# Transformer trunk of sparse attention, gated linear attention, LRU and squared-ReLU MLP

A Trainium2 kernel in Tile, and a series of changes to it. Each change is traced through the code, then its result is given.

For each layer, `plan` lists weight units of 256 rows by 512 columns and one, gz, of 2048 rows by 64 columns, and `ensure` loads them in list order through four `raw` slots and splits each into an F32R `hi` and `lo` tile with seven slots per tag. `form_a` and `form_b` multiply the units other than gz with the split, transposed activations on TensorE, three matmuls per product, and accumulate in PSUM tiles of tag `acc`, which callbacks evacuate on ScalarE and VectorE. The generators `compress`, `nsa`, `gla` and `lru` are queued in `self.bg`, and `pump` interleaves their instructions with the weight passes. In `nsa`, step `j` of group pair `c` treats heads 8c + 2j and 8c + 2j + 1, which share the key-value group 2c + j // 2, and the queries are divided by the head's slope so that one distance table serves all heads. Tile orders every reader after its writer and returns a slot once the last access to its tile, read or write, is done.

## The inputs

The reference program's inputs, by name, type and shape:

~~~text
x: float32 [1, 256, 2048]
p: float32 [2, 1, 256, 256]
norm_mix_pre: float32 [2, 2048]
w_in: float32 [2, 2048, 5696]
nsa_cmp_w: float32 [2, 2, 2048, 64]
nsa_cmp_pe: float32 [2, 2, 32, 64]
lru_conv_w: float32 [2, 4, 512]
lru_conv_b: float32 [2, 512]
lru_wa: float32 [2, 8, 64, 64]
lru_ba: float32 [2, 512]
lru_wi: float32 [2, 8, 64, 64]
lru_bi: float32 [2, 512]
lru_lambda: float32 [2, 512]
gla_w_gate2: float32 [2, 16, 512]
gla_b_gate: float32 [2, 512]
gla_norm: float32 [2, 512]
w_out: float32 [2, 2048, 2048]
norm_mix_post: float32 [2, 2048]
norm_mlp_pre: float32 [2, 2048]
w_up: float32 [2, 2048, 8192]
w_down: float32 [2, 8192, 2048]
norm_mlp_post: float32 [2, 2048]
w_ple_gate: float32 [2, 2048, 2048]
w_ple: float32 [2, 256, 2048]
~~~

## The kernel

This version passes the check below. Parts that the changes do not touch are left out, as marked.

~~~python
import math
from contextlib import ExitStack
import numpy as np
import concourse.bass as bass
import concourse.tile as tile
from concourse import mybir
from concourse._compat import with_exitstack
F32 = mybir.dt.float32
F32R = mybir.dt.float32r
U32 = mybir.dt.uint32
AF = mybir.ActivationFunctionType
ALU = mybir.AluOpType
AX = mybir.AxisListType
PSUM = bass.MemoryType.PSUM
P = 128
D = 2048
T = 256
DIN = 5696
DFF = 8192
NH = 16
PLE = 256
EPS = 1e-6
NEG = -1e30
Q0, KC0, VC0, KS0, VS0, KW0, VW0 = 0, 1024, 1280, 1536, 1792, 2048, 2304
G0, LX0, LY0, GQ0, GK0, GV0, GR0, Z0 = 2560, 2608, 3120, 3632, 4144, 4656, 5168, 5680
NBUF = 7
GRP = 4
RATE = 1.05
C_D, C_DC, C_SL, C_SLC, C_RV, C_GM, C_SM = 0, 256, 288, 352, 384, 386, 514
C_ID = C_END = 770
def consts():
    c = np.zeros((P, C_END + P), np.float32)
    p = np.arange(P)
    slope = np.exp2(np.float32(-8.0) * np.arange(1, NH + 1, dtype=np.float32) / np.float32(NH)).astype(np.float32)
    c[:, C_ID:C_ID + P] = np.eye(P)
    c[:, C_D:C_D + 128] = p[None, :] - p[:, None] - 128
    c[:, C_D + 128:C_D + 256] = np.where(p[None, :] <= p[:, None], p[None, :] - p[:, None], NEG)
    for hf in range(2):
        t = p + 128 * hf
        d = t[:, None] - (16 * np.arange(15)[None, :] + 31)
        c[:, C_DC + 16 * hf:C_DC + 16 * hf + 15] = np.where(d >= 0, -d, NEG)
        c[:, C_DC + 16 * hf + 15] = 2 * NEG
        c[:, C_RV + hf] = (t >= 31)
    for cc in range(2):
        for f in range(4):
            for hf in range(2):
                for x in range(2):
                    sl = slope[8 * cc + 2 * f + x]
                    c[:, C_SL + (cc * 4 + f) * 8 + hf * 4 + x * 2:C_SL + (cc * 4 + f) * 8 + hf * 4 + x * 2 + 2] = sl
                    c[:, C_SLC + cc * 16 + hf * 8 + f * 2 + x] = sl
    c[:, C_GM:C_GM + P] = (p[:, None] <= p[None, :]) & (p[:, None] // 64 == p[None, :] // 64)
    c[:, C_SM:C_SM + 256] = (np.arange(256) % 64 != 0)[None, :]
    return c, slope
class Unit:
    def __init__(self, dmas):
        self.dmas = dmas
class UT:
    def __init__(self, hi, lo):
        self.hi = [t.rearrange("p (k t) -> p k t", k=4) for t in hi]
        self.lo = [t.rearrange("p (k t) -> p k t", k=4) for t in lo]
    def get(self, kt, t0=0, t1=T):
        return self.hi[kt // 4][:, kt % 4, t0:t1], self.lo[kt // 4][:, kt % 4, t0:t1]
class Trunk:
    def __init__(self, ctx, tc, a, depth, dbg=None):
        self.tc, self.nc, self.a, self.depth, self.dbg = tc, tc.nc, a, depth, dbg
        self.n = 0
        pool = lambda name, **k: ctx.enter_context(tc.tile_pool(name=name, bufs=1, **k))
# ... lines 68 to 70 left out
        self.stream = []
        self.loaded = []
        self.bg = []
        self.nrm = [None, None]
        self.par = []
        self.credit = 0.0
    def nm(self, s):
        self.n += 1
        return f"{s}{self.n}"
    def st(self, shape, tag, bufs, dt=F32):
        return self.sb.tile(shape, dt, tag=tag, bufs=bufs, name=self.nm(tag))
    def unit(self, dt=F32):
        return self.st([P, 1024], "u", 26, dt)
    def t2(self, dt=F32):
        return self.st([P, 512], "t2", 9, dt)
    def sm(self, w=8):
        return self.st([P, w], f"sm{w}", 16 if w <= 8 else 8)
    def acc(self):
        return self.ps.tile([P, 512], F32, tag="acc", bufs=4, name=self.nm("acc"))
    def sc(self):
        return self.ps.tile([P, 512], F32, tag="sc", bufs=2, name=self.nm("sc"))
    def tr(self):
        return self.ps.tile([P, 512], F32, tag="tr", bufs=2, name=self.nm("tr"))
    def dma(self, dst, src):
        self.nc.sync.dma_start(dst, src)
    def split(self, hi, lo, src):
        self.nc.scalar.copy(hi, src)
        self.nc.vector.tensor_sub(lo, src, hi.bitcast(F32))
    def tt(self, out, a, b, op=ALU.mult):
        self.nc.vector.tensor_tensor(out, a, b, op=op)
    def stt(self, out, a, s, b, op0=ALU.mult, op1=ALU.add):
        self.nc.vector.scalar_tensor_tensor(out, a, s, b, op0=op0, op1=op1)
    def ts(self, out, a, s1, s2=None, op0=ALU.mult, op1=ALU.add):
        if s2 is None:
            self.nc.vector.tensor_scalar(out, a, s1, None, op0=op0)
        else:
            self.nc.vector.tensor_scalar(out, a, s1, s2, op0=op0, op1=op1)
    def actf(self, out, a, f, **k):
        self.nc.scalar.activation(out, a, f, **k)
    def mm(self, out, l, r, start, stop):
        self.nc.tensor.matmul(out, l, r, start=start, stop=stop, skip_group_check=True)
    def cst(self):
        nc = self.nc
        self.c = self.sb.tile([P, C_END], F32, name="cst")
        self.id_ = self.sb.tile([P, P], F32, name="ident")
        self.dma(self.id_, self.a["cst"][:, C_ID:C_ID + P])
        self.ident = self.id_
        self.mhalf = self.sb.tile([P, 8], F32, name="mhalf")
        nc.gpsimd.memset(self.mhalf, -0.5)
    def cst2(self):
        nc, c = self.nc, self.c
        self.dma(c, self.a["cst"][:, 0:C_END])
        self.idr = self.sb.tile([P, P], F32R, name="idr")
        nc.vector.tensor_copy(self.idr, self.ident)
        self.dr = self.sb.tile([P, 288], F32R, name="dr")
        nc.vector.tensor_copy(self.dr, c[:, C_D:C_D + 288])
    def ensure(self, i):
        nc = self.nc
        while len(self.loaded) <= min(i, len(self.stream) - 1):
            u = self.stream[len(self.loaded)]
            raw = self.st([P, 1024], "raw", 4)
            hi = self.st([P, 1024], "hi", NBUF, F32R)
            lo = self.st([P, 1024], "lo", NBUF, F32R)
            for dst, src in u.dmas:
                self.dma(dst(raw), src)
            self.split(hi, lo, raw)
            self.loaded.append((hi, lo))
    def pump(self, us):
        self.credit = min(self.credit + us * RATE, 4.0)
        while self.credit > 0 and self.bg:
            g = self.bg[0]
            try:
                self.credit -= next(g)
                if len(self.bg) > 1 and g in self.par:
                    self.bg.append(self.bg.pop(0))
            except StopIteration:
                self.bg.pop(0)
        if not self.bg:
            self.credit = 0.0
    def drain(self, gen):
        while gen in self.bg:
            try:
                next(self.bg[0])
            except StopIteration:
                self.bg.pop(0)
    def form_a(self, base, nu, k0, ut, evac, grp=1):
        accs = [self.acc(), self.acc()]
        self.ensure(base)
        for g in range(0, nu, grp):
            us = range(g, min(nu, g + grp))
            for hf in range(2):
                for u in us:
                    self.ensure(base + u)
                    hi, lo = self.loaded[base + u]
                    for k in range(2):
                        kt = k0 + 2 * u + k
                        uh, ul = ut.get(kt, hf * 128, hf * 128 + 128)
                        wh, wl = hi[:, k * 512:k * 512 + 512], lo[:, k * 512:k * 512 + 512]
                        last = u == nu - 1 and k == 1
                        self.mm(accs[hf], uh, wh, u == 0 and k == 0, False)
                        self.mm(accs[hf], uh, wl, False, False)
                        self.mm(accs[hf], ul, wh, False, last)
                    if hf:
                        self.ensure(base + u + NBUF)
                    self.pump(0.72)
                if g + grp >= nu:
                    evac(hf, accs[hf])
    def form_b(self, base, nu, ut, evac, halves=False):
        accs = [self.acc(), self.acc()]
        self.ensure(base)
        def step(u, t0, t1):
            hi, lo = self.loaded[base + u]
            for k in range(2):
                uh, ul = ut.get(2 * u + k, t0, t1)
                first = u == 0 and k == 0
                last = u == nu - 1 and k == 1
                for f in range(4):
                    o = accs[f // 2][:, (f % 2) * 256 + t0:(f % 2) * 256 + t1]
                    w = slice(k * 512 + f * 128, k * 512 + f * 128 + 128)
                    self.mm(o, hi[:, w], uh, first and f % 2 == 0 and t0 == 0, False)
                    self.mm(o, hi[:, w], ul, False, False)
                    self.mm(o, lo[:, w], uh, False, last)
        if halves:
            for g in range(0, nu, GRP):
                us = range(g, min(nu, g + GRP))
                for hf in range(2):
                    for u in us:
                        self.ensure(base + u)
                        step(u, hf * 128, hf * 128 + 128)
                        if hf:
                            self.ensure(base + u + NBUF)
                        self.pump(0.72)
        else:
            for u in range(nu):
                self.ensure(base + u)
                step(u, 0, T)
                self.ensure(base + u + NBUF)
                self.pump(1.45)
        for b in range(2):
            evac(b, accs[b])
    def var(self, ss, out, eps=EPS):
        s = self.sm()
        self.nc.vector.reduce_sum(s[:, 0:1], ss, axis=AX.X)
        self.ts(out, s[:, 0:1], 1.0 / D, eps)
    def rstd(self, ss, eps=EPS, keep=None):
        s = self.sm() if keep is None else keep
        self.var(ss, s[:, 0:1], eps)
        self.nc.gpsimd.tensor_tensor(s[:, 1:2], s[:, 0:1], self.mhalf[:, 0:1], op=ALU.pow)
        return s[:, 1:2]
    def sumsq(self, src, dst):
        j = self.t2()
        self.actf(j, src, AF.Square, accum_out=dst)
    def to_t(self, src, n, hf, ut):
        b = self.tr()
        for k in range(4):
            self.nc.tensor.transpose(b[:, k * 128:k * 128 + 128], src[:, k * 128:k * 128 + 128], self.ident)
        bv = b.rearrange("p (k t) -> p k t", k=4)
        sl = slice(hf * 128, hf * 128 + 128)
        self.split(ut.hi[n][:, :, sl], ut.lo[n][:, :, sl], bv)
    def new_ut(self, n=4):
        return UT([self.unit(F32R) for _ in range(n)], [self.unit(F32R) for _ in range(n)])
    def gain(self, name, i):
        g = [self.unit(), self.unit()]
        for k in range(2):
            self.dma(g[k], self.a[name][i, k * 1024:k * 1024 + 1024].partition_broadcast(P))
        return g
    @staticmethod
    def col(units, n):
        return units[n // 2][:, (n % 2) * 512:(n % 2) * 512 + 512]
    def pre_norm(self, hf, hg, ss, ut):
        self.nrm[hf] = self.st([P, 4], "nrm", 4)
        r = self.rstd(ss, keep=self.nrm[hf])
        for n in range(4):
            c = self.col(hg, n)
            self.ts(c, c, r)
            self.to_t(c, n, hf, ut)
    def plan(self):
        a = self.a
        s = self.stream
        self.base = {}
        def add(key, units):
            self.base[key] = len(s)
            s.extend(units)
        def std(w, r0, c0, n=8):
            return [Unit([(lambda x: x.rearrange("p (k n) -> p k n", k=2),
                           w[r0 + u * 256:r0 + u * 256 + 256, c0:c0 + 512].rearrange("(k p) n -> p k n", p=P))])
                    for u in range(n)]
        def two(w, c0, c1):
            def half(u, c, x):
                return (lambda t: t.rearrange("p (k n) -> p k n", k=2)[:, :, x * 256:x * 256 + 256],
                        w[u * 256:u * 256 + 256, c:c + 256].rearrange("(k p) n -> p k n", p=P))
            return [Unit([half(u, c0, 0), half(u, c1, 1)]) for u in range(8)]
        for i in range(self.depth):
            w = a["w_in"][i]
            add((i, "v"), two(w, VS0, VW0))
            gz = lambda c, n: w[:, c:c + n].rearrange("(k p) n -> p k n", p=P)
            add((i, "gz"), [Unit([(lambda x: x.rearrange("p (k n) -> p k n", k=16)[:, :, 0:16], gz(Z0, 16)),
                                  (lambda x: x.rearrange("p (k n) -> p k n", k=16)[:, :, 16:64], gz(G0, 48))])])
            add((i, "c"), std(w, 0, KC0))
            add((i, "k"), two(w, KS0, KW0))
            for c in range(2):
                add((i, "q", c), std(w, 0, 512 * c))
            for key, c in (("gv", GV0), ("gr", GR0), ("gk", GK0), ("gq", GQ0), ("lx", LX0), ("ly", LY0)):
                add((i, key), std(w, 0, c))
            w = a["w_out"][i]
            for n in range(4):
                add((i, "o1", n), std(w, 0, n * 512, 4))
            for n in range(4):
                add((i, "o2", n), std(w, 1024, n * 512, 4))
            for n in range(2):
                add((i, "pl", n), std(a["w_ple"][i], 0, n * 512, 1))
            for r in range(4):
                for c in range(4):
                    add((i, "up", r, c), std(a["w_up"][i], 0, (r * 4 + c) * 512))
                for n in range(4):
                    add((i, "dn", r, n), std(a["w_down"][i], r * 2048, n * 512))
            for n in range(2, 4):
                add((i, "pl", n), std(a["w_ple"][i], 0, n * 512, 1))
            for n in range(4):
                add((i, "pg", n), std(a["w_ple_gate"][i], 0, n * 512))
    def params(self, i):
        a = self.a
        rows = self.t2()[:, 0:P]
        for k in range(4):
            self.dma(rows[4 * k:4 * k + 4], a["lru_conv_w"][i, k].rearrange("(c p) -> c p", p=P))
        for k, nme in enumerate(("lru_conv_b", "lru_ba", "lru_bi", "lru_lambda", "gla_b_gate")):
            self.dma(rows[16 + 4 * k:20 + 4 * k], a[nme][i].rearrange("(c p) -> c p", p=P))
        for kv in range(2):
            pe = a["nsa_cmp_pe"][i, kv].rearrange("(lp l) d -> lp l d", l=2)
            for sw in range(2):
                for l in range(2):
                    r0 = 36 + 32 * kv + 16 * sw
                    x = l ^ sw
                    self.dma(rows[r0:r0 + 16, x * 64:x * 64 + 64], pe[:, l])
        b = self.tr()
        self.nc.tensor.transpose(b[:, 0:100], rows[0:100], self.ident[0:100, 0:100])
        pc = self.st([P, 100], "pc", 2)
        self.nc.vector.tensor_copy(pc, b[:, 0:100])
        self.pc = pc
        self.cw = lambda k, c: pc[:, 4 * k + c:4 * k + c + 1]
        self.pe = lambda kv, sw: pc[:, 36 + 32 * kv + 16 * sw:52 + 32 * kv + 16 * sw]
        lam = pc[:, 28:32]
        w = self.st([P, 40], "lam", 2)
        ab, e, num, d, w2, acc, sp4 = (w[:, 4 * k:4 * k + 4] for k in range(7))
        hb = w[:, 28:36]
        self.actf(ab, lam, AF.Abs)
        self.actf(e, ab, AF.Exp, scale=-1.0)
        self.ts(d, e, 2.0, op0=ALU.add)
        self.nc.vector.reciprocal(d, d)
        self.tt(num, e, d)
        self.tt(w2, num, num)
        self.ts(acc, w2, 1.0 / 17)
        for m in (15, 13, 11, 9, 7, 5, 3):
            self.stt(acc, acc, 1.0 / m, w2, op0=ALU.add, op1=ALU.mult)
        self.stt(acc, acc, 1.0, num, op0=ALU.add, op1=ALU.mult)
        self.ts(ab, lam, -1.0, 0.0, op0=ALU.mult, op1=ALU.max)
        self.stt(sp4, acc, 2.0, ab, op0=ALU.mult, op1=ALU.add)
        self.ts(sp4, sp4, 4.0)
        self.ts(num, sp4, -1.0)
        self.ts(hb, pc[:, 20:28], 0.5)
        self.sp4, self.nsp4, self.hba, self.hbi = sp4, num, hb[:, 0:4], hb[:, 4:8]
    def layer(self, i, ut):
        nc, a = self.nc, self.a
        B = lambda *k: self.base[(i,) + k]
        wk = [self.unit(), self.unit()]
        for kv in range(2):
            self.dma(wk[kv].rearrange("p (l n) -> p l n", l=16),
                     a["nsa_cmp_w"][i, kv].rearrange("(l p) n -> p l n", p=P))
        v = self.unit().rearrange("p (h b n) -> p h b n", h=2, b=2)
        def ev_v(hf, acc):
            nc.scalar.copy(v[:, hf], acc.rearrange("p (b n) -> p b n", b=2))
        self.form_a(B("v"), 8, 0, ut, ev_v, GRP)
        self.params(i)
        acc = self.acc()
        b0 = B("gz")
        self.ensure(b0)
        hi, lo = (x.rearrange("p (k n) -> p k n", k=16) for x in self.loaded[b0])
        for kt in range(16):
            uh, ul = ut.get(kt)
            self.mm(acc[0:64, 0:T], hi[:, kt], uh, kt == 0, False)
            self.mm(acc[0:64, 0:T], hi[:, kt], ul, False, False)
            self.mm(acc[0:64, 0:T], lo[:, kt], uh, False, kt == 15)
        self.ensure(b0 + NBUF)
        gzt = self.st([64, T], "gzt", 1)
        nc.vector.tensor_copy(gzt, acc[0:64, 0:T])
        b = self.tr()
        for hf in range(2):
            nc.tensor.transpose(b[:, hf * 64:hf * 64 + 64], gzt[:, hf * 128:hf * 128 + 128], self.ident[0:64, 0:64])
        gt = self.st([P, 2, 48], "gt", 1)
        self.actf(gt, b[:, 0:128].rearrange("p (h n) -> p h n", h=2)[:, :, 16:64], AF.Tanh, scale=0.5)
        self.ts(gt, gt, 0.5, 0.5)
        gtv = self.st([P, 2, 16], "gtv", 1)
        self.tt(gtv, gt.rearrange("p h (n b) -> p h n b", b=3)[:, :, :, 0],
                self.c[:, C_RV:C_RV + 2, None].to_broadcast([P, 2, 16]))
        self.gt, self.gtv = gt, gtv
        kc = self.unit().rearrange("p (s c t) -> p s c t", s=2, c=2)
        self.form_b(B("c"), 8, ut, lambda b, acc: nc.scalar.copy(kc[:, b], acc.rearrange("p (c t) -> p c t", c=2)))
        cm = {}
        self.bg.append(self.compress(kc, wk, cm))
        kh, kl = [], []
        for _ in range(2):
            t = self.unit(F32R)
            kh.append(t.rearrange("p (g b t) -> p g b t", g=2, b=2))
            t = self.unit(F32R)
            nc.gpsimd.memset(t.bitcast(F32)[64:128], 0.0)
            kl.append(t.rearrange("p (g b t) -> p g b t", g=2, b=2))
        def ev_k(b, acc):
            for c in range(2):
                for gp in range(2):
                    sl, so = slice(gp * 64, gp * 64 + 64), slice(64 - gp * 64, 128 - gp * 64)
                    pv = acc[sl, c * 256:c * 256 + 256]
                    nc.scalar.copy(kh[c][sl, gp, b], pv)
                    nc.vector.tensor_sub(kl[c][0:64, gp, b], pv, kh[c][sl, gp, b].bitcast(F32))
                    nc.scalar.copy(kh[c][so, gp, b], pv)
        self.form_b(B("k"), 8, ut, ev_k)
        if self.dbg:
            for c in range(2):
                self.dbg("kh", [kh[c].rearrange("p g b t -> p (g b t)"), kl[c].rearrange("p g b t -> p (g b t)")])
        nhi = [self.unit(F32R) for _ in range(2)]
        nlo = [self.unit(F32R) for _ in range(2)]
        nsa = []
        for c in range(2):
            qa = [self.unit(F32R).rearrange("p (j t) -> p j t", j=4) for _ in range(2)]
            def ev_q(b, acc):
                for f in range(2):
                    for x in range(2):
                        j = 2 * f + x
                        s = float(np.float32(0.125) / self.slope[8 * c + 4 * b + j])
                        sl = slice(x * 64, x * 64 + 64)
                        pv = acc[sl, f * 256:f * 256 + 256]
                        nc.scalar.activation(qa[b][sl, j], pv, AF.Copy, scale=s)
                        if x:
                            nc.scalar.activation(qa[b][0:64, j], pv, AF.Copy, scale=s)
                        self.stt(qa[b][64:128, j], pv, s, qa[b][sl, j].bitcast(F32), op0=ALU.mult, op1=ALU.subtract)
            self.form_b(B("q", c), 8, ut, ev_q)
            if self.dbg:
                self.dbg("qa", [x.rearrange("p j t -> p (j t)") for x in qa])
            g = self.nsa(c, qa, kh, kl, v, cm, nhi[c], nlo[c])
            nsa.append(g)
            self.bg.append(g)
        gv = self.unit().rearrange("p (h n) -> p h n", h=2)
        self.form_a(B("gv"), 8, 0, ut, lambda hf, acc: nc.scalar.copy(gv[:, hf], acc))
        gg = self.unit().rearrange("p (h n) -> p h n", h=2)
        def ev_r(hf, acc):
            t = self.t2()
            self.actf(t, acc, AF.Tanh, scale=0.5)
            self.stt(gg[:, hf], t, 1.0, acc, op0=ALU.add, op1=ALU.mult)
        self.form_a(B("gr"), 8, 0, ut, ev_r)
        kt_, qt_ = self.unit(), self.unit()
        self.form_b(B("gk"), 8, ut, lambda b, acc: nc.scalar.copy(kt_[:, b * 512:b * 512 + 512], acc))
        self.form_b(B("gq"), 8, ut, lambda b, acc: nc.scalar.copy(qt_[:, b * 512:b * 512 + 512], acc))
        gl = []
        g_gla = self.gla(i, gzt, kt_, qt_, gv, gg, gl)
        self.bg.append(g_gla)
        xt = self.unit()
        self.form_b(B("lx"), 8, ut, lambda b, acc: nc.scalar.copy(xt[:, b * 512:b * 512 + 512], acc))
        yt = self.unit()
        ll = []
        g_lru = self.lru(i, xt, yt, ll)
        self.bg.append(g_lru)
        self.par += [g_gla, g_lru]
        self.form_b(B("ly"), 8, ut,
                    lambda b, acc: nc.scalar.copy(yt[:, b * 512:b * 512 + 512], acc))
        for g in nsa:
            self.drain(g)
        mix = UT(nhi, nlo)
        pt = [self.t2(F32R).rearrange("p (k t) -> p k t", k=2) for _ in range(2)]
        for hf in range(2):
            praw = self.t2()[:, 0:256]
            self.dma(praw, a["p"][i, 0, hf * 128:hf * 128 + 128])
            b = self.tr()
            for k in range(2):
                nc.tensor.transpose(b[:, k * 128:k * 128 + 128], praw[:, k * 128:k * 128 + 128], self.ident)
            sl = slice(hf * 128, hf * 128 + 128)
            self.split(pt[0][:, :, sl], pt[1][:, :, sl], b[:, 0:256].rearrange("p (k t) -> p k t", k=2))
        class PT:
            def get(s, kt, t0, t1):
                return pt[0][:, kt, t0:t1], pt[1][:, kt, t0:t1]
        gpost = self.gain("norm_mix_post", i)
# ... lines 450 to 462 left out
        def post(hf, n, acc, gpost, y, ss):
            yc = self.col(y[hf], n)
            self.tt(yc, acc, yc, ALU.add)
            self.sumsq(yc, ss[hf][:, n:n + 1])
            self.tt(yc, yc, self.col(gpost, n))
        epsc = [self.st([P, 1], "epsc", 2) for _ in range(2)]
        def ev_o2(hf, acc):
            with self.tc.high_priority():
                post(hf, n, acc, gpost, y, ss)
                if n == 3:
                    r = self.rstd(ss[hf])
                    nr = self.nrm[hf]
                    for m in range(4):
                        h = self.h[hf][m]
                        self.stt(h, self.col(y[hf], m), r, h)
                        t = self.t2()
                        self.stt(t, h, nr[:, 1:2], self.col(gpre, m), op0=ALU.mult, op1=ALU.mult)
                        self.to_t(t, m, hf, u2)
        def finish_norm():
            for hf in range(2):
                s2, v = self.sm(4), self.sm()
                for m in range(4):
                    self.sumsq(self.h[hf][m], s2[:, m:m + 1])
                self.var(s2, v[:, 0:1])
                nc.vector.reciprocal(v[:, 1:2], self.nrm[hf][:, 0:1])
                self.tt(v[:, 2:3], v[:, 0:1], v[:, 1:2])
                self.stt(epsc[hf], v[:, 2:3], EPS, v[:, 2:3], op0=ALU.mult, op1=ALU.mult)
# ... lines 490 to 494 left out
        def ple(n):
            def ev(hf, acc):
                with self.tc.high_priority():
                    nc.scalar.mul(self.col(pp[hf], n), acc, 0.5)
            self.form_a(B("pl", n), 1, 0, PT(), ev)
# ... lines 500 to 506 left out
                def ev_up(b, acc):
                    rl, sq = self.t2(), self.t2()
                    self.actf(rl, acc, AF.Relu)
                    self.tt(sq, rl, rl)
                    sqv = sq.rearrange("p (k t) -> p k t", k=2)
                    self.split(hid.hi[c][:, 2 * b:2 * b + 2], hid.lo[c][:, 2 * b:2 * b + 2], sqv)
                if r == 0 and c == 0:
                    def ev_up0(hf, acc):
                        rl, sq = self.t2(), self.t2()
                        self.actf(rl, acc, AF.Relu)
                        self.tt(sq, rl, rl)
                        self.to_t(sq, 0, hf, hid)
# ... lines 519 to 574 left out
    def compress(self, kc, wk, cm):
# ... lines 576 to 584 left out
        for l in range(2):
            for gp in range(2):
                sl, sg = slice(l * 64, l * 64 + 64), slice(gp * 64, gp * 64 + 64)
                for kv in range(2):
                    pe = self.pe(kv, l ^ gp)[sg].rearrange("p (y x) -> p y x", y=2)
                    src = kc[sg, kv].rearrange("p c (m x l) -> p l x c m", x=8, l=2)[:, l]
                    for y in range(2):
                        pb = pe[:, y, :, None, None].to_broadcast([64, 8, 2, 15])
                        if kv == 0:
                            self.tt(bk[sl, y * 8:y * 8 + 8, gp, :, 0:15], src[:, :, :, y:y + 15], pb, ALU.add)
                        else:
                            self.tt(bv[y][sl, :, :, gp, 0:15], src[:, :, :, y:y + 15], pb, ALU.add)
                yield 1.3
        wkv = [w.rearrange("p (l n) -> p l n", l=16) for w in wk]
        b = self.tr()
        for lp in range(16):
            for gp in range(2):
                self.mm(b[gp * 64:gp * 64 + 64, 0:32], wkv[0][:, lp], bk[:, lp, gp].rearrange("p c n -> p (c n)"),
                        lp == 0, lp == 15)
        kch = self.st([P, 2, 2, 16], "kch", 1, F32R)
        kcl = self.st([P, 2, 2, 16], "kcl", 1, F32R)
        nc.gpsimd.memset(kcl.bitcast(F32), 0.0)
        for gp in range(2):
            sl, so = slice(gp * 64, gp * 64 + 64), slice(64 - gp * 64, 128 - gp * 64)
            pv = b[sl, 0:32].rearrange("p (c n) -> p c n", c=2)
            nc.scalar.copy(kch[sl, :, gp], pv)
            nc.vector.tensor_sub(kcl[0:64, :, gp], pv, kch[sl, :, gp].bitcast(F32))
            nc.scalar.copy(kch[so, :, gp], pv)
        yield 0.3
        b = self.tr()
        for lp in range(16):
            self.mm(b[:, 0:64], bv[lp // 8][:, lp % 8].rearrange("p c g n -> p (c g n)"), wkv[1][:, lp], lp == 0, lp == 15)
        vc = self.st([64, 4, 64], "vcmp", 1)
        for g in range(4):
            for x in range(2):
                nc.scalar.copy(vc[x * 32:x * 32 + 32, g], b[g * 32:g * 32 + 32, 0:64])
        cm["kh"], cm["kl"], cm["v"] = kch, kcl, vc
        if self.dbg:
            self.dbg("vc", [vc, kch, kcl])
        yield 0.8
    def nsa(self, c, qa, kh, kl, v, cm, mhi, mlo):
        nc = self.nc
        qs = lambda j, hf: qa[j // 4][:, j % 4, hf * 128:hf * 128 + 128]
        S = self.sc()[:, 0:256]
        for hf in range(2):
            self.mm(S[:, hf * 128:hf * 128 + 128], self.idr,
                    self.dr[:, None, 256 + 16 * hf:272 + 16 * hf].to_broadcast([P, 8, 16]), hf == 0, False)
            for j in range(8):
                o = S[:, hf * 128 + j * 16:hf * 128 + j * 16 + 16]
                self.mm(o, qs(j, hf), cm["kh"][:, c, j // 4], False, False)
                self.mm(o, qs(j, hf), cm["kl"][:, c, j // 4], False, True)
        Sg = S.rearrange("p (x n) -> p x n", n=16)
        mx = self.sm(16)
        nc.vector.tensor_reduce(mx, Sg, axis=AX.X, op=ALU.max, negate=True)
        pc = self.t2().rearrange("p (x n) -> p x n", n=32)
        nc.gpsimd.memset(pc, 0.0)
        t = self.t2()[:, 0:256].rearrange("p (x n) -> p x n", n=16)
        self.tt(t, Sg, mx[:, :, None].to_broadcast([P, 16, 16]), ALU.add)
        self.tt(t, t, self.c[:, C_SLC + c * 16:C_SLC + c * 16 + 16, None].to_broadcast([P, 16, 16]))
        pcv = pc[:, :, 0:16]
        self.actf(pcv, t, AF.Exp)
        yield 1.2
        den = self.sm(16)
        nc.vector.reduce_sum(den, pcv, axis=AX.X)
        nc.vector.reciprocal(den, den)
        self.tt(den.rearrange("p (h j) -> p h j", h=2), den.rearrange("p (h j) -> p h j", h=2),
                self.gtv[:, :, 8 * c:8 * c + 8])
        self.tt(pcv, pcv, den[:, :, None].to_broadcast([P, 16, 16]))
        pct = self.unit()
        pctv = pct.rearrange("p (j t) -> p j t", j=4)
        for jj in range(2):
            b = self.tr()
# ... lines 657 to 663 left out
        for j in range(4):
            mx, nb, den = self.sm(), self.sm(), self.sm()
            sl8 = self.c[:, C_SL + (c * 4 + j) * 8:C_SL + (c * 4 + j) * 8 + 8]
            pts = []
            gp = j // 2
            for st in range(3):
                S = self.sc()
                if st == 0:
                    self.mm(S, self.idr, self.dr[:, None, 128:256].to_broadcast([P, 4, 128]), True, False)
                    for x in range(2):
                        o = S[:, x * 256:x * 256 + 256]
                        self.mm(o, qs(2 * j + x, 0), kh[c][:, gp, :, 0:128], False, False)
                        self.mm(o, qs(2 * j + x, 0), kl[c][:, gp, :, 0:128], False, True)
                    m0, mw = 0, 4
                else:
                    self.mm(S, self.idr, self.dr[:, None, 0:256].to_broadcast([P, 2, 256]), True, False)
                    x = st - 1
                    self.mm(S, qs(2 * j + x, 1), kh[c][:, gp].rearrange("p b k -> p (b k)"), False, False)
                    self.mm(S, qs(2 * j + x, 1), kl[c][:, gp].rearrange("p b k -> p (b k)"), False, True)
                    m0, mw = 4 + 2 * x, 2
                nc.vector.tensor_reduce(mx[:, m0:m0 + mw], S.rearrange("p (x k) -> p x k", x=mw), axis=AX.X, op=ALU.max,
                                        negate=True)
                self.tt(nb[:, m0:m0 + mw], mx[:, m0:m0 + mw], sl8[:, m0:m0 + mw])
                pe = self.t2()
                kk = 512 // mw
                for x in range(mw):
                    h = 8 * c + 2 * j + (x // 2 if st == 0 else st - 1)
                    self.actf(pe[:, x * kk:x * kk + kk], S[:, x * kk:x * kk + kk], AF.Exp,
                              bias=nb[:, m0 + x:m0 + x + 1], scale=float(self.slope[h]),
                              accum_out=den[:, m0 + x:m0 + x + 1])
                pts.append((pe, m0, mw, kk))
                yield 1.1
            cf = self.sm()
            nc.vector.reciprocal(cf, den)
            gv = self.gt.rearrange("p h (c j g b) -> p h c j g b", c=2, g=2, j=4)[:, :, c, j, :, 1:3]
            self.tt(cf.rearrange("p (h g b) -> p h g b", h=2, g=2), cf.rearrange("p (h g b) -> p h g b", h=2, g=2), gv)
            for pe, m0, mw, kk in pts:
                for x in range(mw):
                    self.ts(pe[:, x * kk:x * kk + kk], pe[:, x * kk:x * kk + kk], cf[:, m0 + x:m0 + x + 1])
            yield 1.4
            PT = [self.unit()[:, 0:768].rearrange("p (b k) -> p b k", b=2) for _ in range(2)]
            for st, (pe, m0, mw, kk) in enumerate(pts):
                b = self.tr()
                for x in range(4):
                    nc.tensor.transpose(b[:, x * 128:x * 128 + 128], pe[:, x * 128:x * 128 + 128], self.ident)
                if st == 0:
                    for x in range(2):
                        nc.scalar.copy(PT[x][:, :, 0:128], b[:, x * 256:x * 256 + 256].rearrange("p (b k) -> p b k", b=2))
                elif st == 1:
                    nc.scalar.copy(PT[0][:, :, 128:384], b.rearrange("p (b k) -> p b k", b=2))
                else:
                    nc.vector.tensor_copy(PT[1][:, :, 128:384], b.rearrange("p (b k) -> p b k", b=2))
            yield 1.2
            o = self.tr()[:, 0:T]
            g = 2 * c + gp
            for x in range(2):
                self.mm(o[x * 64:x * 64 + 64], cm["v"][x * 32:x * 32 + 16, g], pctv[x * 32:x * 32 + 16, j], True, False)
            for br in range(2):
                for kb in range(2):
                    for x in range(2):
                        self.mm(o[x * 64:x * 64 + 64, kb * 128:T], v[:, kb, br, g * 64:g * 64 + 64],
                                PT[x][:, br, (256 if kb else 0):(384 if kb else 256)], False, br == 1 and kb == 1)
            self.split(mhi[:, j * 256:j * 256 + 256], mlo[:, j * 256:j * 256 + 256], o)
            yield 0.5
    def gla_gate(self, gzt, wg2, e1, e2):
        nc = self.nc
        ab, mn = self.unit(), self.unit()
        for b in range(2):
            px = self.sc()
            for x in range(2):
                h = 2 * b + x
                pv = px[:, x * 256:x * 256 + 256]
                self.mm(pv, wg2[:, h * 128:h * 128 + 128], gzt[0:16, :], x == 0, True)
            for x in range(2):
                h = 2 * b + x
                pv = px[:, x * 256:x * 256 + 256]
                bc = self.pc[:, 32 + h:33 + h]
                self.actf(ab[:, h * 256:h * 256 + 256], pv, AF.Abs, bias=bc)
                self.ts(mn[:, h * 256:h * 256 + 256], pv, bc, 0.0, op0=ALU.add, op1=ALU.min)
            yield 1.0
        self.actf(ab, ab, AF.Exp, scale=-1.0)
        self.actf(ab, ab, AF.Ln, bias=1.0)
        self.tt(mn, mn, ab, ALU.subtract)
        yield 2.5
        for h in range(4):
            sl = slice(h * 256, h * 256 + 256)
            nc.vector.tensor_tensor_scan(ab[:, sl], self.c[:, C_SM:C_SM + 256], mn[:, sl], 0.0, op0=ALU.mult, op1=ALU.add)
        self.actf(e1, ab, AF.Exp, scale=1.0 / 16)
        self.actf(e2, ab, AF.Exp, scale=-1.0 / 16)
        yield 1.4
    def gla(self, i, gzt, kt, qt, gv, gg, gl):
        nc = self.nc
        small = self.unit()
# ... lines 757 to 906 left out
    def run(self):
        self.plan()
        a = self.a
        self.h = [[self.sb.tile([P, 512], F32, name=f"h{hf}{n}") for n in range(4)] for hf in range(2)]
# ... lines 911 to 931 left out
@with_exitstack
def trunk(ctx, tc, args, depth=2, dbg=None):
    k = Trunk.__new__(Trunk)
    k.slope = consts()[1]
    k.__init__(ctx, tc, args, depth, dbg)
    k.run()
_INS = ['x', 'p', 'norm_mix_pre', 'w_in', 'nsa_cmp_w', 'nsa_cmp_pe', 'lru_conv_w', 'lru_conv_b', 'lru_wa', 'lru_ba',
        'lru_wi', 'lru_bi', 'lru_lambda', 'gla_w_gate2', 'gla_b_gate', 'gla_norm', 'w_out', 'norm_mix_post',
        'norm_mlp_pre', 'w_up', 'w_down', 'norm_mlp_post', 'w_ple_gate', 'w_ple']
def kernel(**inputs):
# ... lines 942 to 948 left out
    for name in _INS + ["cst"]:
        a = arrays[f"in_{name}_dram"]
        args[name] = nc.dram_tensor(f"in_{name}_dram", a.shape, mybir.dt.from_np(a.dtype), kind="ExternalInput").ap()
    args["out"] = nc.dram_tensor("out_0_dram", (1, T, D), F32, kind="ExternalOutput").ap()
# ... lines 953 to 957 left out
~~~

## The check

Each version is built for the chip and then run in the instruction-level simulator with its race detector on. The run must end, and the outputs must be finite and agree with the reference within bounds. A version can fail by a data race (a PSUM bank conflict among them), a semaphore race, a deadlock, NaN or inf, wrong values, a read of memory that it has not written, or a refusal by the build. The simulator fills memory that was never written with NaN and refuses most reads of bytes that still belong to an earlier tile. Tile gives a tile its slot at its first write; tiles of one tag take their slots in the order in which the code first writes them, while other ready work may be reordered; a deadlock over slots is found when the kernel is built.

## Change 1, to the kernel above

~~~diff
--- before.py
+++ after.py
@@ -26,8 +26,8 @@
 NBUF = 7
 GRP = 4
 RATE = 1.05
-C_D, C_DC, C_SL, C_SLC, C_RV, C_GM, C_SM = 0, 256, 288, 352, 384, 386, 514
-C_ID = C_END = 770
+C_D, C_DC, C_SL, C_SLC, C_QS, C_RV, C_GM, C_SM = 0, 256, 288, 352, 384, 392, 394, 522
+C_ID = C_END = 778
 def consts():
     c = np.zeros((P, C_END + P), np.float32)
     p = np.arange(P)
@@ -42,12 +42,14 @@
         c[:, C_DC + 16 * hf + 15] = 2 * NEG
         c[:, C_RV + hf] = (t >= 31)
     for cc in range(2):
-        for f in range(4):
+        for j in range(4):
             for hf in range(2):
-                for x in range(2):
-                    sl = slope[8 * cc + 2 * f + x]
-                    c[:, C_SL + (cc * 4 + f) * 8 + hf * 4 + x * 2:C_SL + (cc * 4 + f) * 8 + hf * 4 + x * 2 + 2] = sl
-                    c[:, C_SLC + cc * 16 + hf * 8 + f * 2 + x] = sl
+                for gp in range(2):
+                    for br in range(2):
+                        c[:, C_SL + (cc * 4 + j) * 8 + hf * 4 + gp * 2 + br] = slope[8 * cc + 4 * gp + j]
+                    c[:, C_SLC + cc * 16 + hf * 8 + j * 2 + gp] = slope[8 * cc + 4 * gp + j]
+            for gp in range(2):
+                c[gp * 64:gp * 64 + 64, C_QS + cc * 4 + j] = np.float32(0.125) / slope[8 * cc + 4 * gp + j]
     c[:, C_GM:C_GM + P] = (p[:, None] <= p[None, :]) & (p[:, None] // 64 == p[None, :] // 64)
     c[:, C_SM:C_SM + 256] = (np.arange(256) % 64 != 0)[None, :]
     return c, slope
~~~

The change rebuilds the slope tables C_SL and C_SLC for heads numbered 8 * cc + 4 * gp + j, adds a C_QS table, and moves the later constant columns up by eight. Two things are to be checked: whether each slope that nsa reads from C_SL and C_SLC belongs to the head whose scores fill that column, and whether the ranges from C_QS to C_ID stay disjoint.

`ev_q` scales the queries of head 8c + 4b + j by 0.125 over that head's `self.slope`, and `qs(j, hf)` takes `qa[j // 4][:, j % 4, ...]`. Index hf * 8 + j of `Sg` therefore holds the compressed scores of head 8c + j, divided by its slope, and `nsa` multiplies it by column `C_SLC + c * 16` + hf * 8 + j. The new table stores `slope[8 * cc + 4 * gp + j]` at hf * 8 + j * 2 + gp. For cc = 0, index 1 now holds the slope of head 4, 0.177, where head 1 needs 0.5. Only indices 0 and 7 agree. A wrong factor inside `AF.Exp` is not removed by `den`, so six of eight heads get wrong compressed probabilities.

`C_SL` is mismatched too, but it only feeds the bias `nb`. That puts one common factor on a row's `pe` and its `den`, and `cf` divides it out.

The ranges are 352–383 for `C_SLC`, 384–391 for `C_QS`, 392–393 for `C_RV`, 394–521 for `C_GM` and 522–777 for `C_SM`, with `C_ID` at 778. They are disjoint. The wrong values come from `C_SLC` alone.

Verdict: it gives wrong values.

Result: the version gave wrong values.

~~~text
output 0 (1, 256, 2048): relative error 1.042e-01 (under 2e-2 is asked for); farthest at (0, 171, 998): -0.526772677898407 for -2.4010744094848633
~~~

## Change 2, to the kernel above

~~~diff
--- before.py
+++ after.py
@@ -403,8 +403,6 @@
                             nc.scalar.activation(qa[b][0:64, j], pv, AF.Copy, scale=s)
                         self.stt(qa[b][64:128, j], pv, s, qa[b][sl, j].bitcast(F32), op0=ALU.mult, op1=ALU.subtract)
             self.form_b(B("q", c), 8, ut, ev_q)
-            if self.dbg:
-                self.dbg("qa", [x.rearrange("p j t -> p (j t)") for x in qa])
             g = self.nsa(c, qa, kh, kl, v, cm, nhi[c], nlo[c])
             nsa.append(g)
             self.bg.append(g)
@@ -619,8 +617,6 @@
             for x in range(2):
                 nc.scalar.copy(vc[x * 32:x * 32 + 32, g], b[g * 32:g * 32 + 32, 0:64])
         cm["kh"], cm["kl"], cm["v"] = kch, kcl, vc
-        if self.dbg:
-            self.dbg("vc", [vc, kch, kcl])
         yield 0.8
     def nsa(self, c, qa, kh, kl, v, cm, mhi, mlo):
         nc = self.nc
@@ -707,8 +703,9 @@
                 for x in range(4):
                     nc.tensor.transpose(b[:, x * 128:x * 128 + 128], pe[:, x * 128:x * 128 + 128], self.ident)
                 if st == 0:
-                    for x in range(2):
-                        nc.scalar.copy(PT[x][:, :, 0:128], b[:, x * 256:x * 256 + 256].rearrange("p (b k) -> p b k", b=2))
+                    for gp in range(2):
+                        nc.scalar.copy(PT[gp][:, :, 0:128],
+                                       b[:, gp * 256:gp * 256 + 256].rearrange("p (b k) -> p b k", b=2))
                 elif st == 1:
                     nc.scalar.copy(PT[0][:, :, 128:384], b.rearrange("p (b k) -> p b k", b=2))
                 else:
~~~

The change deletes the debug calls for qa and for the compressed keys and values, and renames a loop variable in nsa from x to gp where PT is filled. Two things are to be checked: whether gp equals j // 2 where g = 2 * c + gp is computed, and whether PT[gp][:, :, 0:128] receives the same columns of b as before.

`gp = j // 2` is assigned once at the top of each `j` step in `nsa`, and the score matmuls read `kh[c][:, gp]` with it. The new line `for gp in range(2):` stands in the same function, between that assignment and `g = 2 * c + gp`. A Python loop variable keeps its last value after the loop, so every `j` reaches `g` with gp = 1. For j = 2 and 3 this equals j // 2. For j = 0 and 1 the value should be 0, and `g` becomes 2c + 1 instead of 2c.

Both uses of `g` follow: `cm["v"][x * 32:x * 32 + 16, g]` and `v[:, kb, br, g * 64:g * 64 + 64]`. Heads 8c to 8c + 3 are thus scored against the keys of group 2c and then weight the values of group 2c + 1, in all three branches.

`PT[gp][:, :, 0:128]` receives `b[:, gp * 256:gp * 256 + 256]`, which for 0 and 1 are columns 0–255 and 256–511, the right halves. The fill is sound; the leaked name makes half of the heads in `mhi` and `mlo` wrong.

Verdict: it gives wrong values.

Result: the version gave wrong values.

~~~text
output 0 (1, 256, 2048): relative error 6.922e-01 (under 2e-2 is asked for); farthest at (0, 154, 1282): 1.8258768320083618 for -6.728888511657715
~~~

## Change 3, to the kernel above

~~~diff
--- before.py
+++ after.py
@@ -153,7 +153,7 @@
                 next(self.bg[0])
             except StopIteration:
                 self.bg.pop(0)
-    def form_a(self, base, nu, k0, ut, evac, grp=1):
+    def form_a(self, base, nu, k0, ut, evac, grp=1, side=None):
         accs = [self.acc(), self.acc()]
         self.ensure(base)
         for g in range(0, nu, grp):
@@ -167,8 +167,15 @@
                         uh, ul = ut.get(kt, hf * 128, hf * 128 + 128)
                         wh, wl = hi[:, k * 512:k * 512 + 512], lo[:, k * 512:k * 512 + 512]
                         last = u == nu - 1 and k == 1
+                        if side:
+                            sh, sl, so = side
+                            so = so[:, hf * 64:hf * 64 + 64]
+                            self.mm(so, uh, sh[:, kt], u == 0 and k == 0 and hf == 0, False)
+                            self.mm(so, uh, sl[:, kt], False, False)
                         self.mm(accs[hf], uh, wh, u == 0 and k == 0, False)
                         self.mm(accs[hf], uh, wl, False, False)
+                        if side:
+                            self.mm(so, ul, sh[:, kt], False, last)
                         self.mm(accs[hf], ul, wh, False, last)
                     if hf:
                         self.ensure(base + u + NBUF)
@@ -262,15 +269,16 @@
             return [Unit([half(u, c0, 0), half(u, c1, 1)]) for u in range(8)]
         for i in range(self.depth):
             w = a["w_in"][i]
-            add((i, "v"), two(w, VS0, VW0))
+            add((i, "gv"), std(w, 0, GV0))
             gz = lambda c, n: w[:, c:c + n].rearrange("(k p) n -> p k n", p=P)
             add((i, "gz"), [Unit([(lambda x: x.rearrange("p (k n) -> p k n", k=16)[:, :, 0:16], gz(Z0, 16)),
                                   (lambda x: x.rearrange("p (k n) -> p k n", k=16)[:, :, 16:64], gz(G0, 48))])])
+            add((i, "v"), two(w, VS0, VW0))
             add((i, "c"), std(w, 0, KC0))
             add((i, "k"), two(w, KS0, KW0))
             for c in range(2):
                 add((i, "q", c), std(w, 0, 512 * c))
-            for key, c in (("gv", GV0), ("gr", GR0), ("gk", GK0), ("gq", GQ0), ("lx", LX0), ("ly", LY0)):
+            for key, c in (("gr", GR0), ("gk", GK0), ("gq", GQ0), ("lx", LX0), ("ly", LY0)):
                 add((i, key), std(w, 0, c))
             w = a["w_out"][i]
             for n in range(4):
@@ -336,33 +344,31 @@
         for kv in range(2):
             self.dma(wk[kv].rearrange("p (l n) -> p l n", l=16),
                      a["nsa_cmp_w"][i, kv].rearrange("(l p) n -> p l n", p=P))
+        gv = self.unit().rearrange("p (h n) -> p h n", h=2)
+        self.form_a(B("gv"), 8, 0, ut, lambda hf, acc: nc.scalar.copy(gv[:, hf], acc), GRP)
+        self.params(i)
         v = self.unit().rearrange("p (h b n) -> p h b n", h=2, b=2)
         def ev_v(hf, acc):
             nc.scalar.copy(v[:, hf], acc.rearrange("p (b n) -> p b n", b=2))
-        self.form_a(B("v"), 8, 0, ut, ev_v, GRP)
-        self.params(i)
-        acc = self.acc()
-        b0 = B("gz")
-        self.ensure(b0)
-        hi, lo = (x.rearrange("p (k n) -> p k n", k=16) for x in self.loaded[b0])
-        for kt in range(16):
-            uh, ul = ut.get(kt)
-            self.mm(acc[0:64, 0:T], hi[:, kt], uh, kt == 0, False)
-            self.mm(acc[0:64, 0:T], hi[:, kt], ul, False, False)
-            self.mm(acc[0:64, 0:T], lo[:, kt], uh, False, kt == 15)
-        self.ensure(b0 + NBUF)
-        gzt = self.st([64, T], "gzt", 1)
-        nc.vector.tensor_copy(gzt, acc[0:64, 0:T])
-        b = self.tr()
-        for hf in range(2):
-            nc.tensor.transpose(b[:, hf * 64:hf * 64 + 64], gzt[:, hf * 128:hf * 128 + 128], self.ident[0:64, 0:64])
+        self.ensure(B("gz"))
+        gz = self.sc()
+        shi, slo = (x.rearrange("p (k n) -> p k n", k=16) for x in self.loaded[B("gz")])
+        self.form_a(B("v"), 8, 0, ut, ev_v, 1, (shi, slo, gz))
+        gzv = gz[:, 0:128].rearrange("p (h n) -> p h n", h=2)
         gt = self.st([P, 2, 48], "gt", 1)
-        self.actf(gt, b[:, 0:128].rearrange("p (h n) -> p h n", h=2)[:, :, 16:64], AF.Tanh, scale=0.5)
+        self.actf(gt, gzv[:, :, 16:64], AF.Tanh, scale=0.5)
+        z = self.sm(32)
+        nc.vector.tensor_copy(z.rearrange("p (h n) -> p h n", h=2), gzv[:, :, 0:16])
         self.ts(gt, gt, 0.5, 0.5)
         gtv = self.st([P, 2, 16], "gtv", 1)
         self.tt(gtv, gt.rearrange("p h (n b) -> p h n b", b=3)[:, :, :, 0],
                 self.c[:, C_RV:C_RV + 2, None].to_broadcast([P, 2, 16]))
         self.gt, self.gtv = gt, gtv
+        gzt = self.st([16, T], "gzt", 1)
+        b = self.tr()
+        for hf in range(2):
+            nc.tensor.transpose(b[0:16, hf * 128:hf * 128 + 128], z[:, hf * 16:hf * 16 + 16], self.ident)
+        nc.scalar.copy(gzt, b[0:16, 0:T])
         kc = self.unit().rearrange("p (s c t) -> p s c t", s=2, c=2)
         self.form_b(B("c"), 8, ut, lambda b, acc: nc.scalar.copy(kc[:, b], acc.rearrange("p (c t) -> p c t", c=2)))
         cm = {}
@@ -383,9 +389,6 @@
                     nc.vector.tensor_sub(kl[c][0:64, gp, b], pv, kh[c][sl, gp, b].bitcast(F32))
                     nc.scalar.copy(kh[c][so, gp, b], pv)
         self.form_b(B("k"), 8, ut, ev_k)
-        if self.dbg:
-            for c in range(2):
-                self.dbg("kh", [kh[c].rearrange("p g b t -> p (g b t)"), kl[c].rearrange("p g b t -> p (g b t)")])
         nhi = [self.unit(F32R) for _ in range(2)]
         nlo = [self.unit(F32R) for _ in range(2)]
         nsa = []
@@ -403,8 +406,6 @@
                             nc.scalar.activation(qa[b][0:64, j], pv, AF.Copy, scale=s)
                         self.stt(qa[b][64:128, j], pv, s, qa[b][sl, j].bitcast(F32), op0=ALU.mult, op1=ALU.subtract)
             self.form_b(B("q", c), 8, ut, ev_q)
-            if self.dbg:
-                self.dbg("qa", [x.rearrange("p j t -> p (j t)") for x in qa])
             g = self.nsa(c, qa, kh, kl, v, cm, nhi[c], nlo[c])
             nsa.append(g)
             self.bg.append(g)
~~~

The change forms gv first in each layer, computes the gz projection as side matmuls inside the v pass, and drops two debug calls. Two things are to be checked: whether every form_a(B("gv")) call in layer reads hi and lo tiles that can keep their slots until then, and whether the gz unit's tiles can stay held through the v pass while ensure loads later units.

`plan` now lists the gv units first, as 0 to 7 of layer 0, with gz as 8 and v as 9 to 16. `layer` calls `form_a(B("gv"), ...)` at its start, and the later `self.form_a(B("gv"), 8, 0, ut, ...)` after the q passes is still there. Every gv `hi` tile therefore has readers in both calls and cannot give up its slot before the second.

Tag "hi" has `NBUF` = 7 slots, and units 0 to 6 take them all. Unit 7 needs an eighth. The first call's accumulators need unit 7 for their `last` matmuls, so they stay held. Twelve `acc` tiles (gv, v, c, k, two q passes) are first written before the second call's pair, and the tag has four slots. The v pair waits for unit 9, which queues behind unit 7. The second call never starts, so no gv slot returns: the circle is closed. `raw` fills with units 7 to 10, and layer 1's `kcl` waits for layer 0's, which the stalled `nsa` must still read.

The gz tile adds no circle: it would hold one slot while six rotate through the v pass.

Verdict: it deadlocks.

Result: the version deadlocked.

~~~text
DeadlockException: Deadlock detected!
Tile kcl2021_13093 (needed by I-13094, InstMemset from kernel.py::607) is waiting for a slot of tag 'kcl' of pool 'sb' (bufs=1); all of that tag's slots are held by kcl181_1155.
Tile hi68_287 (needed by I-290, InstTensorCopy from kernel.py::97) is waiting for a slot of tag 'hi' of pool 'sb' (bufs=7); all of that tag's slots are held by hi12_91, hi15_97, hi53_239, hi56_251, hi59_269, hi62_275, hi65_281.
Tile raw79_362 (needed by I-365, InstDMACopy from kernel.py::95) is waiting for a slot of tag 'raw' of pool 'sb' (bufs=4); all of that tag's slots are held by raw67_286, raw70_298, raw73_311, raw76_324.
If the tiles on a line above must be live at the same time, raise bufs= for their tag or give some of them another tag.
  line 954, in kernel: with tile.TileContext(nc) as tc:
~~~

## Change 4, to the kernel above

This one passes the check and is taken as given; a later change starts from it.

~~~diff
--- before.py
+++ after.py
@@ -153,7 +153,7 @@
                 next(self.bg[0])
             except StopIteration:
                 self.bg.pop(0)
-    def form_a(self, base, nu, k0, ut, evac, grp=1):
+    def form_a(self, base, nu, k0, ut, evac, grp=1, side=None):
         accs = [self.acc(), self.acc()]
         self.ensure(base)
         for g in range(0, nu, grp):
@@ -167,8 +167,15 @@
                         uh, ul = ut.get(kt, hf * 128, hf * 128 + 128)
                         wh, wl = hi[:, k * 512:k * 512 + 512], lo[:, k * 512:k * 512 + 512]
                         last = u == nu - 1 and k == 1
+                        if side:
+                            sh, sl, so = side
+                            so = so[:, hf * 64:hf * 64 + 64]
+                            self.mm(so, uh, sh[:, kt], u == 0 and k == 0 and hf == 0, False)
+                            self.mm(so, uh, sl[:, kt], False, False)
                         self.mm(accs[hf], uh, wh, u == 0 and k == 0, False)
                         self.mm(accs[hf], uh, wl, False, False)
+                        if side:
+                            self.mm(so, ul, sh[:, kt], False, last)
                         self.mm(accs[hf], ul, wh, False, last)
                     if hf:
                         self.ensure(base + u + NBUF)
~~~

## Change 5, to the kernel above

~~~diff
--- before.py
+++ after.py
@@ -695,7 +695,7 @@
                 yield 1.1
             cf = self.sm()
             nc.vector.reciprocal(cf, den)
-            gv = self.gt.rearrange("p h (c j g b) -> p h c j g b", c=2, g=2, j=4)[:, :, c, j, :, 1:3]
+            gv = self.gt.rearrange("p h (c g j b) -> p h c g j b", c=2, g=2, j=4)[:, :, c, :, j, 1:3]
             self.tt(cf.rearrange("p (h g b) -> p h g b", h=2, g=2), cf.rearrange("p (h g b) -> p h g b", h=2, g=2), gv)
             for pe, m0, mw, kk in pts:
                 for x in range(mw):
@@ -707,22 +707,23 @@
                 for x in range(4):
                     nc.tensor.transpose(b[:, x * 128:x * 128 + 128], pe[:, x * 128:x * 128 + 128], self.ident)
                 if st == 0:
-                    for x in range(2):
-                        nc.scalar.copy(PT[x][:, :, 0:128], b[:, x * 256:x * 256 + 256].rearrange("p (b k) -> p b k", b=2))
+                    for gp in range(2):
+                        nc.scalar.copy(PT[gp][:, :, 0:128],
+                                       b[:, gp * 256:gp * 256 + 256].rearrange("p (b k) -> p b k", b=2))
                 elif st == 1:
                     nc.scalar.copy(PT[0][:, :, 128:384], b.rearrange("p (b k) -> p b k", b=2))
                 else:
                     nc.vector.tensor_copy(PT[1][:, :, 128:384], b.rearrange("p (b k) -> p b k", b=2))
             yield 1.2
             o = self.tr()[:, 0:T]
-            g = 2 * c + gp
-            for x in range(2):
-                self.mm(o[x * 64:x * 64 + 64], cm["v"][x * 32:x * 32 + 16, g], pctv[x * 32:x * 32 + 16, j], True, False)
+            for gp in range(2):
+                self.mm(o[gp * 64:gp * 64 + 64], cm["v"][gp * 32:gp * 32 + 16, c], pctv[gp * 32:gp * 32 + 16, j], True, False)
             for br in range(2):
                 for kb in range(2):
-                    for x in range(2):
-                        self.mm(o[x * 64:x * 64 + 64, kb * 128:T], v[:, kb, br, g * 64:g * 64 + 64],
-                                PT[x][:, br, (256 if kb else 0):(384 if kb else 256)], False, br == 1 and kb == 1)
+                    for gp in range(2):
+                        g = 2 * c + gp
+                        self.mm(o[gp * 64:gp * 64 + 64, kb * 128:T], v[:, kb, br, g * 64:g * 64 + 64],
+                                PT[gp][:, br, (256 if kb else 0):(384 if kb else 256)], False, br == 1 and kb == 1)
             self.split(mhi[:, j * 256:j * 256 + 256], mlo[:, j * 256:j * 256 + 256], o)
             yield 0.5
     def gla_gate(self, gzt, wg2, e1, e2):
~~~

The change regroups the gate view in nsa and makes the value matmuls take their key-value group from a loop over gp instead of from j // 2. Two things are to be checked: whether PT[gp] and pctv hold probabilities of the head whose gate and value group are now applied, and whether cm["v"][gp * 32:gp * 32 + 16, c] holds the compressed values of group 2 * c + gp.

The score matmuls still use `qs(2 * j + x, ...)` with keys `kh[c][:, gp]`, gp = j // 2, and the value matmuls of the kernel above pair `pctv[x * 32:x * 32 + 16, j]` with the same rows. `PT[x]` therefore holds head 8c + 2j + x, whose value group is 2c + j // 2. The new gate view `"p h (c g j b) -> p h c g j b"` picks gate 8c + 4g + j, and `cf` lays it on column g of the same step. At j = 0 the second head, 8c + 1, gets the gate of head 8c + 4. The value loop sets `g = 2 * c + gp` with gp as the row half, so that head also weights the values of group 2c + 1, although its keys came from group 2c.

`compress` fills `vc[x * 32:x * 32 + 32, g]` from `b[g * 32:g * 32 + 32, 0:64]` for g in 0 to 3, so the second index is the whole group number. The new `cm["v"][gp * 32:gp * 32 + 16, c]` indexes it with c. Both halves read group 0 for c = 0, and group 1 for c = 1, where groups 2 and 3 belong. Gates, local values and compressed values are each mispaired for some heads.

Verdict: it gives wrong values.

Result: the version gave wrong values.

~~~text
output 0 (1, 256, 2048): relative error 6.665e-01 (under 2e-2 is asked for); farthest at (0, 67, 1499): 5.731501579284668 for -3.264155626296997
~~~

## Change 6, on top of change 4

~~~diff
--- before.py
+++ after.py
@@ -269,15 +269,16 @@
             return [Unit([half(u, c0, 0), half(u, c1, 1)]) for u in range(8)]
         for i in range(self.depth):
             w = a["w_in"][i]
-            add((i, "v"), two(w, VS0, VW0))
+            add((i, "gv"), std(w, 0, GV0))
             gz = lambda c, n: w[:, c:c + n].rearrange("(k p) n -> p k n", p=P)
             add((i, "gz"), [Unit([(lambda x: x.rearrange("p (k n) -> p k n", k=16)[:, :, 0:16], gz(Z0, 16)),
                                   (lambda x: x.rearrange("p (k n) -> p k n", k=16)[:, :, 16:64], gz(G0, 48))])])
+            add((i, "v"), two(w, VS0, VW0))
             add((i, "c"), std(w, 0, KC0))
             add((i, "k"), two(w, KS0, KW0))
             for c in range(2):
                 add((i, "q", c), std(w, 0, 512 * c))
-            for key, c in (("gv", GV0), ("gr", GR0), ("gk", GK0), ("gq", GQ0), ("lx", LX0), ("ly", LY0)):
+            for key, c in (("gr", GR0), ("gk", GK0), ("gq", GQ0), ("lx", LX0), ("ly", LY0)):
                 add((i, key), std(w, 0, c))
             w = a["w_out"][i]
             for n in range(4):
@@ -343,33 +344,31 @@
         for kv in range(2):
             self.dma(wk[kv].rearrange("p (l n) -> p l n", l=16),
                      a["nsa_cmp_w"][i, kv].rearrange("(l p) n -> p l n", p=P))
+        gv = self.unit().rearrange("p (h n) -> p h n", h=2)
+        self.form_a(B("gv"), 8, 0, ut, lambda hf, acc: nc.scalar.copy(gv[:, hf], acc), GRP)
+        self.params(i)
         v = self.unit().rearrange("p (h b n) -> p h b n", h=2, b=2)
         def ev_v(hf, acc):
             nc.scalar.copy(v[:, hf], acc.rearrange("p (b n) -> p b n", b=2))
-        self.form_a(B("v"), 8, 0, ut, ev_v, GRP)
-        self.params(i)
-        acc = self.acc()
-        b0 = B("gz")
-        self.ensure(b0)
-        hi, lo = (x.rearrange("p (k n) -> p k n", k=16) for x in self.loaded[b0])
-        for kt in range(16):
-            uh, ul = ut.get(kt)
-            self.mm(acc[0:64, 0:T], hi[:, kt], uh, kt == 0, False)
-            self.mm(acc[0:64, 0:T], hi[:, kt], ul, False, False)
-            self.mm(acc[0:64, 0:T], lo[:, kt], uh, False, kt == 15)
-        self.ensure(b0 + NBUF)
-        gzt = self.st([64, T], "gzt", 1)
-        nc.vector.tensor_copy(gzt, acc[0:64, 0:T])
-        b = self.tr()
-        for hf in range(2):
-            nc.tensor.transpose(b[:, hf * 64:hf * 64 + 64], gzt[:, hf * 128:hf * 128 + 128], self.ident[0:64, 0:64])
+        self.ensure(B("gz"))
+        gz = self.sc()
+        shi, slo = (x.rearrange("p (k n) -> p k n", k=16) for x in self.loaded[B("gz")])
+        self.form_a(B("v"), 8, 0, ut, ev_v, 1, (shi, slo, gz))
+        gzv = gz[:, 0:128].rearrange("p (h n) -> p h n", h=2)
         gt = self.st([P, 2, 48], "gt", 1)
-        self.actf(gt, b[:, 0:128].rearrange("p (h n) -> p h n", h=2)[:, :, 16:64], AF.Tanh, scale=0.5)
+        self.actf(gt, gzv[:, :, 16:64], AF.Tanh, scale=0.5)
+        z = self.sm(32)
+        nc.vector.tensor_copy(z.rearrange("p (h n) -> p h n", h=2), gzv[:, :, 0:16])
         self.ts(gt, gt, 0.5, 0.5)
         gtv = self.st([P, 2, 16], "gtv", 1)
         self.tt(gtv, gt.rearrange("p h (n b) -> p h n b", b=3)[:, :, :, 0],
                 self.c[:, C_RV:C_RV + 2, None].to_broadcast([P, 2, 16]))
         self.gt, self.gtv = gt, gtv
+        gzt = self.st([16, T], "gzt", 1)
+        b = self.tr()
+        for hf in range(2):
+            nc.tensor.transpose(b[0:16, hf * 128:hf * 128 + 128], z[:, hf * 16:hf * 16 + 16], self.ident)
+        nc.scalar.copy(gzt, b[0:16, 0:T])
         kc = self.unit().rearrange("p (s c t) -> p s c t", s=2, c=2)
         self.form_b(B("c"), 8, ut, lambda b, acc: nc.scalar.copy(kc[:, b], acc.rearrange("p (c t) -> p c t", c=2)))
         cm = {}
@@ -390,9 +389,6 @@
                     nc.vector.tensor_sub(kl[c][0:64, gp, b], pv, kh[c][sl, gp, b].bitcast(F32))
                     nc.scalar.copy(kh[c][so, gp, b], pv)
         self.form_b(B("k"), 8, ut, ev_k)
-        if self.dbg:
-            for c in range(2):
-                self.dbg("kh", [kh[c].rearrange("p g b t -> p (g b t)"), kl[c].rearrange("p g b t -> p (g b t)")])
         nhi = [self.unit(F32R) for _ in range(2)]
         nlo = [self.unit(F32R) for _ in range(2)]
         nsa = []
@@ -410,13 +406,9 @@
                             nc.scalar.activation(qa[b][0:64, j], pv, AF.Copy, scale=s)
                         self.stt(qa[b][64:128, j], pv, s, qa[b][sl, j].bitcast(F32), op0=ALU.mult, op1=ALU.subtract)
             self.form_b(B("q", c), 8, ut, ev_q)
-            if self.dbg:
-                self.dbg("qa", [x.rearrange("p j t -> p (j t)") for x in qa])
             g = self.nsa(c, qa, kh, kl, v, cm, nhi[c], nlo[c])
             nsa.append(g)
             self.bg.append(g)
-        gv = self.unit().rearrange("p (h n) -> p h n", h=2)
-        self.form_a(B("gv"), 8, 0, ut, lambda hf, acc: nc.scalar.copy(gv[:, hf], acc))
         gg = self.unit().rearrange("p (h n) -> p h n", h=2)
         def ev_r(hf, acc):
             t = self.t2()
@@ -626,8 +618,6 @@
             for x in range(2):
                 nc.scalar.copy(vc[x * 32:x * 32 + 32, g], b[g * 32:g * 32 + 32, 0:64])
         cm["kh"], cm["kl"], cm["v"] = kch, kcl, vc
-        if self.dbg:
-            self.dbg("vc", [vc, kch, kcl])
         yield 0.8
     def nsa(self, c, qa, kh, kl, v, cm, mhi, mlo):
         nc = self.nc
@@ -714,8 +704,9 @@
                 for x in range(4):
                     nc.tensor.transpose(b[:, x * 128:x * 128 + 128], pe[:, x * 128:x * 128 + 128], self.ident)
                 if st == 0:
-                    for x in range(2):
-                        nc.scalar.copy(PT[x][:, :, 0:128], b[:, x * 256:x * 256 + 256].rearrange("p (b k) -> p b k", b=2))
+                    for gp in range(2):
+                        nc.scalar.copy(PT[gp][:, :, 0:128],
+                                       b[:, gp * 256:gp * 256 + 256].rearrange("p (b k) -> p b k", b=2))
                 elif st == 1:
                     nc.scalar.copy(PT[0][:, :, 128:384], b.rearrange("p (b k) -> p b k", b=2))
                 else:
~~~

The change forms gv first in each layer, computes gz through the side argument during the v pass, drops debug calls, and renames a loop variable in nsa to gp. Two things are to be checked: whether gp equals j // 2 where g = 2 * c + gp is computed, and whether the gz unit's hi and lo tiles can stay held through the v pass while ensure loads later units.

`gp = j // 2` is set at the head of each `j` step in `nsa`, and the line `g = 2 * c + gp` reads it after `PT` is filled. In the version it starts from, that fill loops over `x`; now it is `for gp in range(2):`, which leaves gp = 1. For j = 0 and 1, `g` is then 2c + 1, while the scores were formed with `kh[c][:, 0]`, the keys of group 2c. Heads 8c to 8c + 3 combine the values of the wrong group from `cm["v"]` and `v`, and `split` writes that into `mhi` and `mlo`.

The gv pass now occurs once, so its units leave their slots as it proceeds. gz is unit 8 of the layer and is last read by the v pass at u = 7, hf = 1, so it holds one of seven `hi` and one of seven `lo` slots. Six remain for units u + 1 to u + 6, counted from the first v unit, when `self.ensure(base + u + NBUF)` asks for unit u + 7. That tile waits for unit u + 1, whose matmuls already have their tiles and accumulators. The slots keep rotating and the build ends; the values are wrong.

Verdict: it gives wrong values.

Result: the version gave wrong values.

~~~text
output 0 (1, 256, 2048): relative error 6.922e-01 (under 2e-2 is asked for); farthest at (0, 154, 1282): 1.825877070426941 for -6.728888511657715
~~~
